# A change to a kernel

A Trainium2 kernel in raw Bass. Each change is traced through the code before it is run; then its result is given, and at the end why.

## The inputs

From the reference program:

~~~python
D_MODEL = 1024
BATCH = 1
SEQ = 256
DEPTH = 4
CHUNK = 64
QBLOCK = 128
ROPE_THETA = 10000.0
NORM_EPS = 1e-6
N_MIXERS = 3
A_HEADS = 8
A_QK_DIM = 64
A_V_DIM = 2 * A_QK_DIM
A_WIDTH = A_HEADS * A_V_DIM
A_QK_WIDTH = A_HEADS * 2 * A_QK_DIM
A_IN = 2 * A_QK_WIDTH + A_WIDTH + A_WIDTH
B_WIDTH = D_MODEL
B_CONV = 31
B_IN = 3 * B_WIDTH
C_HEADS = 8
C_NOPE = 128
C_ROPE = 64
C_QK = C_NOPE + C_ROPE
C_V = 128
C_Q_LORA = 256
C_KV_LORA = 128
C_WIDTH = C_HEADS * C_V
C_IN = C_Q_LORA + C_KV_LORA + C_ROPE + C_WIDTH
N_A = (DEPTH + 2) // 3
N_B = (DEPTH + 1) // 3
N_C = DEPTH // 3
DEPTH_2 = 2
N_EVEN = (DEPTH_2 + 1) // 2
N_ODD = DEPTH_2 // 2
N_Q_HEADS = 8
N_KV_HEADS = 2
HEAD_DIM = 64
Q_GROUP = N_Q_HEADS // N_KV_HEADS
WINDOW = 128
ATTN_BLOCK = 128
ALIBI_MAX = 8.0
CONV_WIDTH_B = D_MODEL // 2
CONV_GROUPS_B = 8
CONV_K_B = 3
Q_DIM = N_Q_HEADS * HEAD_DIM
KV_DIM = N_KV_HEADS * HEAD_DIM
EVEN_IN = Q_DIM + 2 * KV_DIM + 3 * CONV_WIDTH_B
EVEN_MIX = Q_DIM + CONV_WIDTH_B
def setup_inputs(seed=0):
    out = dict(first_inputs(seed))
    for name, value in second_inputs(seed + 1).items():
        if name != "x":
            out[name + "_2"] = value
    return out
def setup_inputs(seed=0):
    import zlib
    import numpy as np
    out = dict(_drawn_inputs(seed))
    spreads = {}
    factors = {'a_norm_g': 3.728,
     'a_q_norm_g': 4.632,
     'a_k_norm_g': 5.767,
     'a_sub_norm_g': 5.764,
     'b_norm_g': 5.924,
     'b_b_in': 8.0,
     'b_conv_b': 8.0,
     'b_ln_g': 8.0,
     'b_ln_b': 8.0,
     'c_norm_g': 5.523,
     'c_cq_norm_g': 8.0,
     'c_ckv_norm_g': 8.0,
     'c_q_norm_g': 8.0,
     'c_k_norm_g': 7.915,
     'norm_mix_2': 3.826,
     'norm_ffn_2': 21.504,
     'hy_q_gain_2': 64.0,
     'hy_k_gain_2': 64.0,
     'hy_sinks_2': 43.152,
     'rg_conv_b_2': 30.162,
     'rg_gate_a_b_2': 64.0,
     'rg_gate_x_b_2': 64.0}
    for name, (base, spread) in spreads.items():
        noise = np.random.default_rng([zlib.crc32(name.encode()), seed]).standard_normal(out[name].shape)
        drawn = base * np.exp(spread * noise) if base else spread * noise
        out[name] = __import__('jax').numpy.asarray(drawn.astype(out[name].dtype))
    for name, factor in factors.items():
        out[name] = (out[name] * factor).astype(out[name].dtype)
    return out
~~~

## The kernel

This version passes the check below. Parts that the changes do not touch are left out, as marked.

~~~python
from contextlib import ExitStack
import numpy as np
import concourse.bass as bass
from concourse import mybir
ALU = mybir.AluOpType
ACT = mybir.ActivationFunctionType
F32 = mybir.dt.float32
F32R = mybir.dt.float32r
I32 = mybir.dt.int32
U32 = mybir.dt.uint32
AX = mybir.AxisListType.X
P = 128
SEQ = 256
TILES = SEQ // P
D = 1024
KC = D // P
# ... lines 17 to 34 left out
FF_STEP = 512
# ... lines 36 to 39 left out
SPLIT = 3
# ... lines 41 to 53 left out
N_ROWS = 64
# ... lines 55 to 65 left out
def columns(inputs):
    rows = np.zeros((N_ROWS, D), np.float32)
    for name, (row, n, width) in VECTOR_ROWS.items():
# ... lines 69 to 72 left out
def constants(inputs):
    half = A_QK // 2
# ... lines 75 to 81 left out
    parts = {
# ... lines 83 to 93 left out
    at, col = {}, 0
    for name, a in parts.items():
        at[name] = (col, a.shape[1])
        col += a.shape[1]
    return np.ascontiguousarray(np.concatenate(list(parts.values()), axis=1).astype(np.float32)), at
class Banks:
    SHORT, LONG = 0, 4
    def __init__(self):
        self.turns = {0: 0, 4: 0}
        self.at = {}
        self.order = {}
        self.in_parts = {}
        self.ticks = {}
    def plan(self, name, ring=0, parts=False):
        n = self.turns[ring]
        self.turns[ring] += 1
        self.at[name] = (ring + n % 4, n // 4)
        self.order[name] = len(self.order)
        if parts:
            self.in_parts[name] = len(self.in_parts)
    def again(self, name, before):
        bank, use = self.at[before]
        self.at[name] = (bank, use + 1)
class Steps:
    def __init__(self, eng, sem):
        self.eng, self.sem, self.done = eng, sem, 0
    def link(self, instruction):
        self.done = self.done + 1
        instruction.then_inc(self.sem, 1)
        self.eng.wait_ge(self.sem, self.done)
def attention_order(layer):
    order = []
    for s in range(ITEMS + 5):
        if s < ITEMS:
            order.append(("scores", s))
        if 0 <= s - 2 < ITEMS:
            order.append(("weights", s - 2))
        if 0 <= s - 3 < ITEMS:
            order.append(("values", s - 3))
        g = (s - 8) // GROUP
        if s >= 8 and (s - 8) % GROUP == 0:
            order.append(("output", g))
# ... lines 136 to 139 left out
def a_order():
    order = []
    for n, u in enumerate(A_FIRST):
        order += [("product", 2 * u), ("product", 2 * u + 1)]
        before = A_FIRST[n - 1]
# ... lines 145 to 155 left out
def a_attention_order():
    order = []
    for s in range(ITEMS + 6):
        order.append(("step", s))
        if s < ITEMS:
            order.append(("scores", s))
        order += [("piece", piece) for piece in A_PIECES.get(s, [])]
        if 0 <= s - 2 < ITEMS:
            order.append(("weights", s - 2))
        if 0 <= s - 3 < ITEMS:
            order.append(("values", s - 3))
        g = (s - 8) // GROUP
        if s >= 8 and (s - 8) % GROUP == 0:
            order.append(("output", g))
    return order
def piece_name(layer, piece):
    kind, u, half, t = piece
# ... lines 173 to 176 left out
def b_order():
    order = []
    for i in range(len(B_PRODUCTS)):
        order.append(("product", i))
        if i % 2 == 1 and 3 <= i < 10:
            order.append(("taps", i // 2 - 1))
    return order
def c_order():
    order = [("low", 0), ("low", 1), ("gate", 0), ("gate", 1), ("lowturn", 0), ("lowturn", 1), ("gate", 2), ("gate", 3)]
    for pair in range(5):
# ... lines 187 to 198 left out
    first, last = [("gates", h) for h in range(4)], [("gates", h) for h in range(4, R_HEADS)]
    return [("x", 0), ("x", 1), ("x", 2)] + first + [("x", 3), ("y", 0)] + last + [("y", 1), ("y", 2), ("y", 3)]
def ffn_order():
    order = []
# ... lines 203 to 213 left out
    order = []
# ... lines 215 to 228 left out
RAW_NORM = {"b": 2, "c": 3, "h": 5, "r": 7}
RAW_NORMS = tuple(RAW_NORM.values())
# ... lines 231 to 233 left out
def plan_banks():
    banks = Banks()
    def norm(n):
        for i in range(2 if n in RAW_NORMS else 0, 4):
            banks.plan(("norm", n, i), parts=n != 1)
    def attention(layer):
        for kind, i in attention_order(layer):
            if kind == "values":
                if i % GROUP == 0:
                    banks.plan((layer, "values", i // GROUP), Banks.LONG)
            else:
                banks.plan((layer, kind, i), parts=kind == "output")
    def a_attention(layer):
        for kind, i in a_attention_order():
            if kind == "step":
                banks.ticks[(layer, i)] = len(banks.order)
            elif kind == "piece":
                if i[2] == 0:
                    banks.plan(piece_name(layer, i), Banks.LONG)
                if i[3] == 1:
                    banks.ticks[(layer,) + i[0:3]] = len(banks.order)
            elif kind == "values":
                if i % GROUP == 0:
                    banks.plan((layer, "values", i // GROUP), Banks.LONG)
            else:
                banks.plan((layer, kind, i), parts=kind == "output")
    def out(layer):
        for i in range(4):
            banks.plan((layer, "out", i), Banks.LONG)
            if layer in RAW_NORM and i == 1:
                for part in range(2):
                    banks.plan(("norm", RAW_NORM[layer], part), parts=True)
    def in_order(layer, order, parts=()):
        for kind, i in order:
            banks.plan((layer, kind, i), parts=kind in parts)
    norm(0)
    in_order("a0", a_order())
    a_attention("a0")
    norm(1)
    for kind, i in b_order():
        banks.plan(("b", kind, i), Banks.LONG if kind == "taps" else Banks.SHORT)
    banks.plan(("b", "sum"), Banks.LONG)
    banks.plan(("b", "squares"), Banks.LONG)
    out("b")
    norm(2)
# ... lines 279 to 281 left out
    norm(3)
    in_order("a1", a_order())
    a_attention("a1")
    norm(4)
    in_order("h", h_order())
    attention("h")
    out("h")
    norm(5)
    for kind, j, t in ffn_order():
        if kind != "down":
            banks.plan(("ffn", kind, j, t), parts=kind == "turn")
    out("ffn")
# ... lines 294 to 300 stand in the diff
    banks.plan("places")
    banks.plan("totals")
    for i in range(2):
        banks.plan(("moe", "first", i), parts=True)
    for kind, j in moe_order():
        if kind != "down":
            banks.plan(("moe", kind, j), parts=kind in ("gather", "turn"))
    for half in range(2):
        banks.plan(("moe", "expert", half), Banks.LONG, parts=True)
    for i in range(2):
        banks.plan(("moe", "scatter", i), Banks.LONG)
# ... lines 312 to 315 left out
class Granule:
    def __init__(self, src, shape, last, step, plain=False):
        self.src, self.shape, self.last, self.step, self.plain = src, shape, last, step, plain
        self.number = 0
# ... lines 320 to 322 left out
def plan_granules(w, banks):
    granules, first = [], {}
    halves = 0
    def rows(a, c0, c1, col, n):
        return packed(a[P * c0:P * c1, col:col + n])
    def halved(a, col, n, tickets):
        nonlocal halves
        halves += 1
        granules.append(Granule(rows(a, 0, 4, col, n), (4, n), halves, banks.order[tickets[0]] - 1))
        granules.append(Granule(rows(a, 4, 8, col, n), (4, n), tickets[1], banks.order[tickets[1]]))
    def in_pieces(a, layer, kind, u):
        nonlocal halves
        halves += 1
        for half, last in ((0, halves), (1, (layer, kind, 2 * u + 1))):
            granules.append(Granule(rows(a, 4 * half, 4 * half + 4, 512 * u, 512), (4, 512), last, banks.ticks[(layer, kind, u, half)] - 1))
    def whole(a, col, n, last, plain=False):
        granules.append(Granule(rows(a, 0, a.shape[0] // P, col, n), (a.shape[0] // P, n), last, banks.order[last], plain))
    def out(layer, a):
        for n in range(2):
            halved(a, 512 * n, 512, [(layer, "out", 2 * n), (layer, "out", 2 * n + 1)])
    for layer in ("a0", "b", "c", "a1", "h", "ffn", "r"):
        first[layer] = len(granules)
# ... lines 345 to 352 left out
        if layer == "b":
            for i, (kind, pair) in enumerate(B_PRODUCTS):
# ... lines 355 to 374 left out
        if layer == "ffn":
            for kind, j, t in ffn_order():
                if kind in ("gate", "up") and t == 0:
                    halved(w[f"ffn_w_{kind}_2"][0], FF_STEP * j, FF_STEP, [(layer, kind, j, 0), (layer, kind, j, 1)])
                if kind == "down":
                    for half in range(2):
                        row = FF_STEP * j + 2 * P * half
                        src = packed(w["ffn_w_down_2"][0][row:row + 2 * P, :])
                        if j == FF_STEPS - 1 and half == 1:
                            granules.append(Granule(src, (2, D), (layer, "out", 3), banks.order[(layer, "out", 3)]))
                        else:
                            halves += 1
                            before = ("up", j + 1, 1) if j < FF_STEPS - 1 else ("turn", j, 1)
                            granules.append(Granule(src, (2, D), halves, banks.order[(layer,) + before]))
        if layer == "r":
            a = w["rg_w_in_2"][0]
            for kind, i in r_order():
                if kind == "gates" and i == 0:
                    gates = [packed(w[f"rg_gate_{g}_w_2"][0].reshape(R_HEADS * P, P)) for g in "ax"]
                    granules.append(Granule(np.concatenate(gates, axis=1), (2 * R_HEADS, P), (layer, "gates", R_HEADS - 1),
# ... lines 395 to 401 stand in the diff
    return granules, first, halves
ARENA = 12320
class Parts:
    def __init__(self, high, low):
        self.high, self.low = high, low
    def __getitem__(self, index):
        return Parts(self.high[index], self.low[index])
    def rearrange(self, pattern, **sizes):
        return Parts(self.high.rearrange(pattern, **sizes), self.low.rearrange(pattern, **sizes))
class Buffers:
    pass
class Core:
    def __init__(self, nc, ctx, w, consts, const_at, out, banks, plan):
        self.nc, self.w, self.consts, self.out = nc, w, consts, out
        self.banks = banks
        self.granules, self.first_granule, self.halves = plan
# ... lines 418 to 425 left out
        self.high = sb("high", [P, SPLIT, GRANULE], F32R)
        self.low = sb("low", [P, SPLIT, GRANULE], F32R)
# ... lines 428 to 430 left out
        self.yT = Parts(sb("yT_high", [P, KC, SEQ], F32R), sb("yT_low", [P, KC, SEQ], F32R))
# ... lines 432 to 444 left out
        self.ident, self.before, self.ones, self.mean = const("ident"), const("before"), const("ones"), const("mean")
# ... lines 446 to 450 left out
        at = 0
        def small(n):
            nonlocal at
            at += n
            return self.small[:, at - n:at]
# ... lines 456 to 479 left out
        assert at <= 672
# ... lines 481 to 494 left out
        self.half_done = sem("half_done")
# ... lines 496 to 540 left out
        self.r_mixed = sem("r_mixed")
        self.r_gated = sem("r_gated")
        self.r_high_ready = sem("r_high_ready")
# ... lines 544 to 561 left out
    def bank(self, name):
        return self.psum[:, self.banks.at[name][0], :]
    def take(self, pe, name, more=0):
        b, use = self.banks.at[name]
        if use > 0:
            pe.wait_ge(self.freed[b], use + more)
    def fill(self, matmul, name):
        matmul.then_inc(self.filled[self.banks.at[name][0]], 1)
    def wait_filled(self, eng, name, more=0):
        b, use = self.banks.at[name]
        eng.wait_ge(self.filled[b], use + 1 + more)
    def release(self, instruction, name):
        instruction.then_inc(self.freed[self.banks.at[name][0]], 1)
    def wait_released(self, eng, name, more=0):
        b, use = self.banks.at[name]
        eng.wait_ge(self.freed[b], use + 1 + more)
# ... lines 578 to 581 left out
    def wait_used(self, eng, last):
        if isinstance(last, int):
            eng.wait_ge(self.half_done, last)
        else:
            self.wait_filled(eng, last)
    def column(self, name, c, row=0):
# ... lines 588 to 617 left out
def ahead(k, eng, name):
    engine = "act" if eng is k.nc.scalar else "dve"
    step = name if isinstance(name, int) else k.banks.order[name]
    while k.split_so_far[engine] < len(k.granules):
        g = k.split_so_far[engine]
        granule = k.granules[g]
        if not granule.plain:
            n = granule.number
            if n >= SPLIT and split_granules(k)[n - SPLIT].step >= step:
                return
            if g >= RAW and k.granules[g - RAW].plain and k.granules[g - RAW].step >= step:
                return
            if engine == "act":
                if n >= SPLIT:
                    k.wait_used(eng, split_granules(k)[n - SPLIT].last)
                k.wait_landed(eng, g)
            split(k, eng, n % SPLIT, g % RAW, granule.shape[0] * granule.shape[1], granule.number)
        k.split_so_far[engine] += 1
def split_granules(k):
    return [granule for granule in k.granules if not granule.plain]
def split(k, eng, slot, raw_slot, n, number):
    high, low, raw = k.high[:, slot, 0:n], k.low[:, slot, 0:n], k.raw[:, raw_slot, 0:n]
    if eng is k.nc.scalar:
        eng.activation(high, raw, ACT.Copy).then_inc(k.high_ready, 1)
    else:
        eng.wait_ge(k.high_ready, number + 1)
        eng.tensor_tensor(low, raw, high.bitcast(F32), ALU.subtract).then_inc(k.low_ready, 1)
def split_first_piece(k, eng):
# ... lines 646 to 648 left out
    for c in range(4):
        high, low, raw = (a[:, 0, n * c:n * (c + 1)] for a in (k.high, k.low, k.raw))
        if eng is k.nc.scalar:
            eng.activation(high, raw, ACT.Copy).then_inc(k.first_high if c < 3 else k.high_ready, 1)
        else:
# ... lines 654 to 657 left out
            eng.tensor_tensor(low, raw, high.bitcast(F32), ALU.subtract).then_inc(k.first_low if c < 3 else k.low_ready, 1)
    k.split_so_far["act" if eng is k.nc.scalar else "dve"] = 1
def wait_split(k, pe, g):
    pe.wait_ge(k.low_ready, k.granules[g].number + 1)
def granule_parts(k, g, c):
    n, slot = k.granules[g].shape[1], k.granules[g].number % SPLIT
    parts = Parts(k.high[:, slot, 0:c * n], k.low[:, slot, 0:c * n])
    return parts.rearrange("p (c n) -> p c n", c=c)
def three_passes(pe, out, lhs, rhs, start, stop):
    pe.matmul(out, lhs.high, rhs.high, start=start, stop=False)
    pe.matmul(out, lhs.high, rhs.low, start=False, stop=False)
    return pe.matmul(out, lhs.low, rhs.high, start=False, stop=stop)
# ... lines 670 to 675 left out
def rope_tables(k, v, steps, tables, gain, tile_tables=True):
    half = A_QK // 2
# ... lines 678 to 683 left out
    steps = k.engine_steps["dve"]
# ... lines 685 to 718 left out
def high_parts(k, act, n, parts):
    gain = NORM_GAIN[n]
    for i in parts:
        name = ("norm", n, i)
        k.wait_filled(act, name)
        for c in (2 * i, 2 * i + 1):
            last = act.activation(k.hT.high[:, c, :], k.bank(name)[:, SEQ * (c % 2):SEQ * (c % 2 + 1)], ACT.Copy,
                                  scale=k.column(gain[0], c, gain[1]))
        last.then_inc(k.part_ready, 1)
def low_parts(k, v, n, parts):
    gain = NORM_GAIN[n]
    for i in parts:
        name = ("norm", n, i)
        k.wait_part(v, name)
        for c in (2 * i, 2 * i + 1):
            last = v.scalar_tensor_tensor(k.hT.low[:, c, :], k.bank(name)[:, SEQ * (c % 2):SEQ * (c % 2 + 1)],
                                          k.column(gain[0], c, gain[1]), k.hT.high[:, c, :].bitcast(F32), ALU.mult, ALU.subtract)
        k.release(last, name)
def half_squares(k, act, layer, half):
    for t in range(TILES):
        k.wait_released(act, (layer, "out", 2 * half + t))
        place = 2 * half + t
        last = act.activation(k.h[:, t, 512 * half:512 * (half + 1)], k.x[:, t, 512 * half:512 * (half + 1)], ACT.Square,
                              scale=float(D) ** -0.5, accum_out=k.half_ms[:, place:place + 1])
        if half == 1:
            last.then_inc(k.ms_ready, 1)
def turn_x(k, pe, n, parts):
    layer = [name for name in RAW_NORM if RAW_NORM[name] == n][0]
    for i in parts:
        k.take(pe, ("norm", n, i))
        for t in range(TILES):
            k.wait_released(pe, (layer, "out", 2 * (i // 2) + t))
        for c in (2 * i, 2 * i + 1):
            for t in range(TILES):
                first = SEQ * (c % 2) + P * t
                last = pe.transpose(k.bank(("norm", n, i))[:, first:first + P], k.x[:, t, P * c:P * (c + 1)], k.ident)
        k.fill(last, ("norm", n, i))
def norm_scalar(k, act, n, x_from):
    if n in RAW_NORMS:
        half_squares(k, act, x_from[0][0], 1)
        high_parts(k, act, n, (2, 3))
        if n not in UNSCALED:
            act.wait_ge(k.rstd_ready, n + 1)
            act.activation(k.h[:, 0, :], k.x[:, 0, :], ACT.Copy, scale=k.rstd[:, 0:1]).then_inc(k.h_ready, 1)
# ... lines 763 to 771 left out
    act.activation(k.h[:, 0, :], k.x[:, 0, :], ACT.Copy, scale=k.rstd[:, 0:1]).then_inc(k.h_ready, 1)
# ... lines 773 to 838 left out
        steps = k.engine_steps["pool"]
# ... lines 840 to 866 left out
def wait_normed(k, pe, parts):
    n, done = k.normed
    for i in range(done, parts):
        k.wait_released(pe, ("norm", n, i))
    k.normed = (n, max(done, parts))
def products(k, pe, names, g, lhs, kc, n, first=0, halves=2, ready=None, turn=None):
    for half in range(halves):
# ... lines 874 to 879 left out
        for t, name in enumerate(names):
            if half == 0:
                k.take(pe, name)
            for c in range(chunks):
                at = half * chunks + c
                if lhs is k.hT:
                    wait_normed(k, pe, at // 2 + 1)
# ... lines 887 to 898 left out
        if half < halves - 1:
            last.then_inc(k.half_done, 1)
# ... lines 901 to 906 left out
    for half in range(2):
# ... lines 908 to 912 left out
def out_tensor(k, pe, layer, ready=None):
    g = k.first_granule[NEXT_LAYER[layer]] - 4
    for n in range(2):
        products(k, pe, [(layer, "out", 2 * n), (layer, "out", 2 * n + 1)], g + 2 * n, k.yT, KC, 512, ready=ready if n == 0 else None,
                 turn=RAW_NORM.get(layer) if n == 1 else None)
NEXT_LAYER = {"a0": "b", "b": "c", "c": "a1", "a1": "h", "h": "ffn", "ffn": "r", "r": "moe"}
def out_scalar(k, act, layer):
    for i, name in enumerate(out_names(layer)):
        ahead(k, act, name)
        if layer in RAW_NORM and i == 1:
            high_parts(k, act, RAW_NORM[layer], (0, 1))
            half_squares(k, act, layer, 0)
def out_vector(k, v, layer):
    for n in range(2):
        for t in range(TILES):
            add_to_x(k, v, (layer, "out", 2 * n + t), t, n)
        if layer in RAW_NORM and n == 0:
            low_parts(k, v, RAW_NORM[layer], (0, 1))
def add_to_x(k, v, name, t, n):
    ahead(k, v, name)
    k.wait_filled(v, name)
    part = k.x[:, t, 512 * n:512 * (n + 1)]
    k.release(v.tensor_tensor(part, part, k.bank(name), ALU.add), name)
# ... lines 936 to 954 left out
    for step, i in attention_order(layer):
# ... lines 956 to 1000 left out
def attention_scalar(k, act, layer, b):
# ... lines 1002 to 1004 left out
    for s in range(ITEMS + 5):
# ... lines 1006 to 1025 left out
        if s >= 8 and (s - 8) % GROUP == 0:
# ... lines 1027 to 1030 left out
            act.activation(k.yT.high[:, n * half:n * (half + 1), P * t:P * (t + 1)], src, ACT.Copy).then_inc(k.part_ready, 1)
    out_scalar(k, act, layer)
def attention_vector(k, v, layer, b):
    steps = k.engine_steps["dve"]
# ... lines 1035 to 1125 left out
def a_piece(k, pe, layer, piece):
    kind, u, half, t = piece
# ... lines 1128 to 1137 left out
    for c in range(4):
        at = 4 * half + c
        last = three_passes(pe, k.bank(name), lhs[:, at, P * t:P * (t + 1)], w[:, c, :], at == 0, at == KC - 1)
    if half == 1:
        k.fill(last, name)
    elif t == 1:
        last.then_inc(k.half_done, 1)
def a_tensor(k, pe, j):
    b, layer = a_buffers(k, j), f"a{j}"
# ... lines 1147 to 1165 left out
    layer = f"a{j}"
# ... lines 1167 to 1169 left out
    for step, i in a_attention_order():
# ... lines 1171 to 1212 left out
    b, layer = a_buffers(k, j), f"a{j}"
    for kind, i in a_order():
        name = (layer, kind, i)
        bank = k.bank(name)
# ... lines 1217 to 1255 left out
    layer = f"a{j}"
# ... lines 1257 to 1298 left out
def a_attention_vector(k, v, j, b):
    layer = f"a{j}"
    steps = k.engine_steps["dve"]
    probs, weights, turned = attention_buffers(k)
    base = ITEMS * ATTENTIONS[layer]
    for s in range(ITEMS + 5):
# ... lines 1305 to 1326 left out
        if s >= 7 and (s - 7) % GROUP == 0 and g < 4:
# ... lines 1328 to 1343 left out
            v.wait_ge(steps.sem, steps.done)
# ... lines 1345 to 1365 left out
    b, layer = a_buffers(k, j), f"a{j}"
    steps = k.engine_steps["dve"]
# ... lines 1368 to 1402 left out
def rotate_raw(k, v, steps, squares, cos, sin, b, out, name):
    half = A_QK // 2
# ... lines 1405 to 1412 left out
    v.wait_ge(steps.sem, steps.done)
# ... lines 1414 to 1416 left out
    half = A_QK // 2
# ... lines 1418 to 1428 left out
def a_pool(k, pool, j):
    b, layer = a_buffers(k, j), f"a{j}"
    k.wait_filled(pool, ("norm", 3 * j, 3))
# ... lines 1432 to 1435 left out
    steps = k.engine_steps["pool"]
# ... lines 1437 to 1458 left out
    b.padded = k.carve(KC, CONV_TAPS - 1 + SEQ)
# ... lines 1460 to 1471 left out
def b_pool(k, pool):
    b = b_buffers(k)
    k.wait_filled(pool, ("norm", 1, 3))
    for pair in range(4):
        if pair >= 2:
            k.wait_filled(pool, ("b", "taps", pair - 2))
        for half in range(2):
# ... lines 1479 to 1512 left out
def b_scalar(k, act):
    b = b_buffers(k)
    for i, (kind, pair) in enumerate(B_PRODUCTS):
# ... lines 1516 to 1522 left out
        for half in range(2):
# ... lines 1524 to 1533 left out
    for c in range(KC + 1):
# ... lines 1535 to 1538 left out
        if c >= 1:
            act.wait_ge(k.b_gated, c)
            act.activation(k.yT.high[:, c - 1, :], b.squares[:, c - 1, :], ACT.Copy).then_inc(k.b_high_ready, 1)
    out_scalar(k, act, "b")
def b_vector(k, v):
    b = b_buffers(k)
    steps = k.engine_steps["dve"]
# ... lines 1546 to 1551 left out
        for half in range(2):
# ... lines 1553 to 1559 left out
    def taps(pair):
        for tap in range(TENSOR_TAPS, CONV_TAPS):
            if tap == NEXT_GATE and pair < 3:
                gate(pair + 1)
            for half in range(2):
                c = 2 * pair + half
                window, weight = b.padded[:, c, tap:tap + SEQ], k.column("b_conv_w", c, tap)
                if tap > TENSOR_TAPS:
                    v.wait_ge(steps.sem, steps.done - 1)
# ... lines 1569 to 1576 left out
        for half in range(2):
            c = 2 * pair + half
            v.wait_ge(steps.sem, steps.done - 1 + half)
# ... lines 1580 to 1582 left out
        v.sem_inc(k.freed[k.banks.at[name][0]], 1)
    gate(0)
    for pair in range(4):
# ... lines 1586 to 1590 left out
    for c in range(KC):
        v.tensor_tensor(b.conv[:, c, :], b.conv[:, c, :], k.bank(("b", "sum"))[:, 0:SEQ], ALU.subtract).then_inc(k.b_mean_gone, 1)
    v.wait_ge(k.b_mean_gone, KC)
    v.sem_inc(k.freed[k.banks.at[("b", "sum")][0]], 1)
# ... lines 1595 to 1626 left out
    b.low, b.q = a[:, 0:1024].rearrange("p (s n) -> p s n", s=2), a[:, 0:1024].rearrange("p (s n) -> p s n", s=2)
# ... lines 1628 to 1637 left out
        bank = k.bank(name)
# ... lines 1639 to 1672 left out
def c_scalar(k, act):
# ... lines 1674 to 1676 left out
    steps = k.engine_steps["act"]
    for kind, i in c_order():
        name = ("c", kind, i)
        bank = k.bank(name)
# ... lines 1681 to 1683 left out
        if kind in ("low", "q", "kv"):
            parts = {
# ... lines 1686 to 1700 left out
            if kind == "kv":
                heads = bank.rearrange("p (h n) -> p h n", h=2)
                dst = b.v[:, i % 2, 256 * (i // 2):256 * (i // 2 + 1)].rearrange("p (h n) -> p h n", h=2)
                act.activation(dst, heads[:, :, C_NOPE:], ACT.Copy).then_inc(k.c_v_ready, 1)
# ... lines 1705 to 1707 left out
        if kind == "lowturn":
# ... lines 1709 to 1712 left out
            act.activation(b.kropeT[C_ROPE:P, 1, tile], bank[C_ROPE:P, 3 * P:4 * P], ACT.Copy).then_inc(k.part_ready, 1)
# ... lines 1714 to 1723 left out
def c_vector(k, v):
    b = c_buffers(k)
    steps = k.engine_steps["dve"]
# ... lines 1727 to 1731 left out
    for kind, i in c_order():
        name = ("c", kind, i)
        bank = k.bank(name)
# ... lines 1735 to 1760 left out
        if kind == "q":
# ... lines 1762 to 1771 left out
            v.sem_inc(k.freed[k.banks.at[name][0]], 1)
# ... lines 1773 to 1787 left out
def rope_one(k, v, steps, bank, root, cos, sin, b, out):
    half = C_ROPE // 2
# ... lines 1790 to 1794 left out
    v.wait_ge(steps.sem, steps.done)
# ... lines 1796 to 1818 left out
    b.padded = k.carve(4, H_TAPS - 1 + SEQ)
# ... lines 1820 to 1850 left out
def h_scalar(k, act):
# ... lines 1852 to 1854 left out
    for kind, i in h_order():
        name = ("h", kind, i)
        bank = k.bank(name)
# ... lines 1858 to 1872 left out
        if kind == "kturn":
            act.activation(b.kT[0:H_DIM, 0, tile], bank[0:H_DIM, 0:P], ACT.Copy)
            k.release(act.activation(b.kT[H_DIM:P, 1, tile], bank[H_DIM:P, 0:P], ACT.Copy), name)
    ahead(k, act, ("h", "scores", 0))
    attention_scalar(k, act, "h", b)
def h_vector(k, v):
    b = h_buffers(k)
    steps = k.engine_steps["dve"]
    pad = H_TAPS - 1
    v.memset(b.kT[:, :, :], 0.0).then_inc(k.cleared, 1)
    steps.link(v.memset(b.padded[:, :, 0:pad], 0.0))
    n = 0
    for kind, i in h_order():
        name = ("h", kind, i)
        bank = k.bank(name)
        ahead(k, v, name)
        if kind in ("q", "kv"):
# ... lines 1890 to 1901 left out
            if kind == "q":
                for side in range(2):
                    out = b.q[:, i, :].rearrange("p (j s d) -> p j s d", s=2, d=H_DIM)[:, :, side, :]
                    heads = slice(4 * side, 4 * side + 4)
# ... lines 1906 to 1910 left out
        if kind == "value":
            k.wait_released(v, ("h", "shift", i))
            k.wait_filled(v, name)
            k.release(v.tensor_tensor(b.padded[:, 2 * i:2 * i + 2, pad:], bank.rearrange("p (c t) -> p c t", c=2),
                                      b.shift[:, i, :].rearrange("p (c t) -> p c t", c=2), ALU.mult), name)
            k.wait_released(v, name)
            for tap in range(H_TAPS):
                for c in (2 * i, 2 * i + 1):
                    window, weight = b.padded[:, c, tap:tap + SEQ], k.column("hy_conv_w_2", c, tap)
# ... lines 1920 to 1923 left out
        if kind == "gate":
            k.wait_filled(v, name)
            mixed, chunks = b.conv[:, 2 * i:2 * i + 2, :], slice(4 + 2 * i, 6 + 2 * i)
            steps.link(v.tensor_tensor(mixed, bank.rearrange("p (c t) -> p c t", c=2), mixed, ALU.mult))
            steps.link(v.tensor_copy(k.yT.high[:, chunks, :], mixed))
            k.release(v.tensor_tensor(k.yT.low[:, chunks, :], mixed, k.yT.high[:, chunks, :].bitcast(F32), ALU.subtract), name)
# ... lines 1930 to 1943 left out
def hidden_parts(k):
    return k.yT.rearrange("p c n -> p (c n)")[:, 0:2 * FF_STEP].rearrange("p (t n) -> p t n", t=2)
def ffn_tensor(k, pe):
    b = ffn_buffers(k)
    g = k.first_granule["ffn"]
    for kind, j, t in ffn_order():
# ... lines 1950 to 1953 left out
        if kind == "turn":
            k.wait_released(pe, ("ffn", "up", j, t))
            k.take(pe, name)
            for c in range(4):
                last = pe.transpose(k.bank(name)[:, P * c:P * (c + 1)], b.hidden[:, t, P * c:P * (c + 1)], k.ident)
            k.fill(last, name)
        if kind == "down":
            for t in range(TILES):
                k.wait_released(pe, ("ffn", "turn", j, t))
            for half in range(2):
                first, final = j == 0 and half == 0, j == FF_STEPS - 1 and half == 1
                wait_split(k, pe, g)
                w = granule_parts(k, g, 2)
                for n in range(2):
                    for t in range(TILES):
                        out = ("ffn", "out", 2 * n + t)
                        if first:
                            k.take(pe, out)
                        for c in range(2):
                            at = P * (2 * half + c)
                            last = three_passes(pe, k.bank(out), b.hiddenT[:, t, at:at + P], w[:, c, 512 * n:512 * (n + 1)],
                                                first and c == 0, final and c == 1)
                        if final:
                            k.fill(last, out)
                if not final:
                    last.then_inc(k.half_done, 1)
                g += 1
def ffn_scalar(k, act):
    b = ffn_buffers(k)
    for kind, j, t in ffn_order():
# ... lines 1984 to 1992 left out
        if kind == "turn":
            k.wait_filled(act, name)
            act.activation(b.hiddenT.high[:, t, :], k.bank(name), ACT.Copy).then_inc(k.part_ready, 1)
    out_scalar(k, act, "ffn")
def ffn_vector(k, v):
    b = ffn_buffers(k)
    for kind, j, t in ffn_order():
# ... lines 2000 to 2010 left out
        if kind == "turn":
            k.wait_part(v, name)
            k.release(v.tensor_tensor(b.hiddenT.low[:, t, :], k.bank(name), b.hiddenT.high[:, t, :].bitcast(F32), ALU.subtract), name)
    out_vector(k, v, "ffn")
def r_buffers(k):
    k.reset_arena()
    b = Buffers()
    b.padded = k.carve(KC, R_TAPS - 1 + SEQ)
    b.conv = k.carve(KC, SEQ)
    b.keep = k.carve(KC, SEQ)
    b.take = k.carve(KC, SEQ)
    b.gelu = k.carve(KC, SEQ)
# ... lines 2023 to 2025 left out
def r_tensor(k, pe):
    b = r_buffers(k)
    g = k.first_granule["r"]
    for kind, i in r_order():
        name = ("r", kind, i)
        if kind in ("x", "y"):
            channel_product(k, pe, name, g)
            g += 1
        else:
            if i == 0:
                k.wait_landed(pe, g)
                w = k.raw[:, g % RAW, :].rearrange("p (g h n) -> p g h n", g=2, h=R_HEADS)
                g += 1
            pe.wait_ge(k.r_conv_ready, i + 1)
            k.take(pe, name)
# ... lines 2041 to 2047 stand in the diff
    act.activation(k.router_parts.high[:, :, :], k.router[:, :, :], ACT.Copy).then_inc(k.router_high_ready, 1)
    def x(i):
        name = ("r", "x", i)
        ahead(k, act, name)
        k.wait_filled(act, name)
        k.release(act.activation(b.padded[:, 2 * i:2 * i + 2, R_TAPS - 1:], k.bank(name).rearrange("p (c t) -> p c t", c=2),
                                 ACT.Copy), name)
    def gates(heads):
        for i in heads:
            name = ("r", "gates", i)
            bank = k.bank(name)
# ... lines 2059 to 2061 left out
            k.release(act.activation(b.take[:, i, :], bank[:, SEQ:2 * SEQ], ACT.Sigmoid, bias=k.column("rg_gate_x_b_2", i)), name)
# ... lines 2063 to 2069 left out
        for c in heads:
            act.wait_ge(k.r_root_in, c + 1)
            act.activation(b.root[:, c, 1:], b.keep[:, c, 1:], ACT.Sqrt).then_inc(k.r_root_ready, 1)
    for i in range(3):
        x(i)
    gates(range(4))
    act.wait_ge(k.r_decay_ready, 1)
    decays(range(4))
    x(3)
    roots(range(4))
    ahead(k, act, ("r", "y", 0))
    gates(range(4, R_HEADS))
# ... lines 2082 to 2096 stand in the diff
    v.tensor_tensor(k.router_parts.low[:, :, :], k.router[:, :, :], k.router_parts.high[:, :, :].bitcast(F32), ALU.subtract)\
     .then_inc(k.router_low_ready, 1)
    steps = k.engine_steps["dve"]
    pad = R_TAPS - 1
    v.tensor_scalar(k.negdecay, k.decay, -1.0, None, ALU.mult).then_inc(k.r_decay_ready, 1)
    steps.link(v.memset(b.padded[:, :, 0:pad], 0.0))
    def conv(pair):
        ahead(k, v, ("r", "x", pair))
        k.wait_released(v, ("r", "x", pair))
        for tap in range(R_TAPS):
            for c in (2 * pair, 2 * pair + 1):
                window, weight = b.padded[:, c, tap:tap + SEQ], k.column("rg_conv_w_2", c, tap)
# ... lines 2109 to 2116 left out
    def root_inputs(heads):
        for c in heads:
            v.wait_ge(k.r_decays, c + 1)
            square = b.padded[:, c, 0:SEQ]
            steps.link(v.tensor_tensor(square, b.decay[:, c, :], b.decay[:, c, :], ALU.mult))
            v.scalar_tensor_tensor(b.keep[:, c, :], square, 1.0, b.keep[:, c, :], ALU.add, ALU.mult).then_inc(k.r_root_in, 1)
            v.tensor_tensor(b.conv[:, c, :], b.conv[:, c, :], b.take[:, c, :], ALU.mult).then_inc(steps.sem, 1)
            steps.done += 1
        v.wait_ge(steps.sem, steps.done)
    def scans(heads):
        for c in heads:
            v.wait_ge(k.r_root_ready, c + 1)
# ... lines 2129 to 2140 stand in the diff
    conv(2)
    v.wait_ge(k.r_conv_ready, 6)
    root_inputs(range(4))
    conv(3)
    v.wait_ge(k.r_conv_ready, KC)
    ahead(k, v, ("r", "y", 0))
    scans(range(4))
# ... lines 2148 to 2161 stand in the diff
def moe_buffers(k):
    k.reset_arena()
    b = Buffers()
    b.placed = k.carve(TILES, SLOTS)
    b.silu = k.carve(2, FF_STEP)
    b.hidden = k.carve(2, FF_STEP)
    b.logits = b.hidden[:, 0, 0:SEQ]
    free = k.hT.rearrange("p c n -> p (c n)")
    b.out = free[:, 0:D]
    b.unplaced = free.high[:, D:D + TILES * P].rearrange("p (t q) -> p t q", t=TILES)
    b.hiddenT = hidden_parts(k)
    b.tokens = k.yT.rearrange("p c n -> p (c n)")[:, 2 * FF_STEP:].rearrange("p (c n) -> p c n", c=KC)
# ... lines 2174 to 2185 left out
def table_entry(k, eng, i):
    at = k.work[0:1, i:i + 1] if isinstance(i, int) else k.work[0:1, bass.ds(i, 1)]
    return eng.value_load(at, min_val=0, max_val=N_EXPERTS - 1)
def round_granules():
    order, granules, halves = moe_order(), [], 0
    for index, (kind, j) in enumerate(order):
        if kind in ("gate", "up"):
            halves += 1
            granules.append((kind, j, 0, halves, index - 1))
            granules.append((kind, j, 1, (kind, j), index))
        if kind == "down":
            for half in range(2):
                if j == FF_STEPS - 1 and half == 1:
                    granules.append((kind, j, half, ("expert", 1), index - 1))
                else:
                    halves += 1
                    granules.append((kind, j, half, halves, index - 1))
    return granules, halves
# ... lines 2204 to 2206 left out
def round_number(k, i, t):
    before = k.granules[-1]
    return before.number + 1 + i + ROUND * t
def load_round(k, sp, t, expert):
    for i, (kind, j, half, _, _) in enumerate(ROUND_GRANULES):
# ... lines 2212 to 2220 left out
def wait_round_used(k, eng, i, t):
    last = ROUND_GRANULES[i][3]
    if isinstance(last, int):
        eng.wait_ge(k.half_done, k.halves + last + ROUND_HALVES * t)
# ... lines 2225 to 2229 left out
def split_round(k, eng, done, index, t):
    while done < ROUND and ROUND_GRANULES[done - SPLIT][4] < index:
        if eng is k.nc.scalar:
            wait_round_used(k, eng, done - SPLIT, t)
        split_one(k, eng, done, t)
        done += 1
    return done
# ... lines 2237 to 2246 left out
def moe_tensor(k, pe):
    b = moe_buffers(k)
    pe.wait_ge(k.router_low_ready, 1)
    k.take(pe, "logits")
    for half in range(2):
        if half == 1:
            turn_x(k, pe, k.to_turn, (2, 3))
        for c in range(4 * half, 4 * half + 4):
            wait_normed(k, pe, c // 2 + 1)
            last = three_passes(pe, k.bank("logits")[0:N_EXPERTS, 0:SEQ], k.router_parts[:, c, :], k.hT[:, c, :], c == 0, c == KC - 1)
    k.fill(last, "logits")
    k.wait_released(pe, "logits")
    k.take(pe, "token logits")
    for t in range(TILES):
        last = pe.transpose(k.bank("token logits")[:, N_EXPERTS * t:N_EXPERTS * (t + 1)], b.logits[0:N_EXPERTS, P * t:P * (t + 1)],
                            k.ident[0:N_EXPERTS, 0:N_EXPERTS])
    k.fill(last, "token logits")
    pe.wait_ge(k.routed, 1)
    k.take(pe, "places")
    k.take(pe, "totals")
    chosen0, chosen1 = k.chosen[:, 0, :], k.chosen[:, 1, :]
    bank = k.bank("places")
    pe.matmul(bank[:, 0:16], k.before, k.chosen.rearrange("p t e -> p (t e)"), start=True, stop=False)
    k.fill(pe.matmul(bank[:, 8:16], k.ones, chosen0, start=False, stop=True), "places")
    bank = k.bank("totals")
    pe.matmul(bank[:, 0:8], k.ones, chosen0, start=True, stop=False)
    k.fill(pe.matmul(bank[:, 0:8], k.ones, chosen1, start=False, stop=True), "totals")
# ... lines 2274 to 2287 left out
def scatter_tensor(k, pe, b, i, t):
    half, tile = i // 2, i % 2
# ... lines 2290 to 2293 left out
    k.take(pe, name, 2 * t)
    cols = slice(512 * half, 512 * (half + 1))
    pe.matmul(k.bank(name), b.unplaced[:, tile, :], b.out.high[:, cols], start=True, stop=False)
    k.fill(pe.matmul(k.bank(name), b.unplaced[:, tile, :], b.out.low[:, cols], start=False, stop=True), name)
def gather_tensor(k, pe, b, name, i, more):
    k.take(pe, name, more)
# ... lines 2300 to 2303 left out
    k.fill(last, name)
def gather_scalar(k, act, b, name, i, more):
    k.wait_filled(act, name, more)
    for c in range(4 * i, 4 * i + 4):
        last = act.activation(b.tokens.high[:, c, :], k.bank(name)[:, P * (c % 4):P * (c % 4 + 1)], ACT.Copy,
                              scale=k.column("norm_ffn_2", c, 1))
    last.then_inc(k.part_ready, 1)
def gather_vector(k, v, b, name, i, more, more_parts):
    k.wait_filled(v, name, more)
    k.wait_part(v, name, more_parts)
    for c in range(4 * i, 4 * i + 4):
        last = v.scalar_tensor_tensor(b.tokens.low[:, c, :], k.bank(name)[:, P * (c % 4):P * (c % 4 + 1)],
                                      k.column("norm_ffn_2", c, 1), b.tokens.high[:, c, :].bitcast(F32), ALU.mult, ALU.subtract)
    k.release(last, name)
def moe_round_tensor(k, pe, b, t, before):
# ... lines 2319 to 2321 left out
    for kind, i in moe_order():
        name = ("moe", kind, i)
        if kind in ("gate", "up"):
            for half in range(2):
# ... lines 2326 to 2334 left out
                for c in range(4):
                    at = 4 * half + c
                    last = three_passes(pe, k.bank(name), b.tokens[:, at, :], w[:, c, :], at == 0, at == KC - 1)
                if half == 0:
                    last.then_inc(k.half_done, 1)
# ... lines 2340 to 2360 left out
        if kind == "down":
            k.wait_released(pe, ("moe", "turn", i), more)
            for half in range(2):
# ... lines 2364 to 2366 left out
                for n in range(2):
# ... lines 2368 to 2370 left out
                    for c in range(2):
                        at = P * (2 * half + c)
# ... lines 2373 to 2376 left out
                if not stop:
                    last.then_inc(k.half_done, 1)
                i_granule += 1
def round_parts(k, i, c):
    slot = round_number(k, i, 0) % SPLIT
    parts = Parts(k.high[:, slot, :], k.low[:, slot, :])
    return parts.rearrange("p (c n) -> p c n", c=c)
def moe_scalar(k, act):
# ... lines 2385 to 2390 left out
    def one_round(t, pipelined):
        more = short_turns(t)
        done = SPLIT
        for index, (kind, i) in enumerate(moe_order()):
            name = ("moe", kind, i)
            done = split_round(k, act, done, index, t)
# ... lines 2397 to 2401 left out
            if kind == "turn":
                k.wait_filled(act, name, more)
                act.activation(b.hiddenT.high[:, i % 2, :], k.bank(name), ACT.Copy).then_inc(k.part_ready, 1)
# ... lines 2405 to 2409 left out
        for half in range(2):
            name = ("moe", "expert", half)
            k.wait_filled(act, name, t)
            act.activation(b.out.high[:, 512 * half:512 * (half + 1)], k.bank(name), ACT.Copy).then_inc(k.part_ready, 1)
# ... lines 2414 to 2424 left out
def moe_vector(k, v):
    b = moe_buffers(k)
    steps = k.engine_steps["dve"]
# ... lines 2428 to 2437 left out
    v.wait_ge(steps.sem, steps.done)
# ... lines 2439 to 2441 left out
    v.wait_ge(steps.sem, steps.done)
# ... lines 2443 to 2451 left out
    bank = k.bank("places")
# ... lines 2453 to 2488 left out
    def scatter(t, expert, i):
        half, tile = i // 2, i % 2
        name = ("moe", "scatter", i)
        k.wait_filled(v, name, 2 * t)
        part = k.x[:, tile, 512 * half:512 * (half + 1)]
        weight = k.weight[:, tile, expert:expert + 1] if isinstance(expert, int) else k.weight[:, tile, bass.ds(expert, 1)]
        k.release(v.scalar_tensor_tensor(part, k.bank(name), weight, part, ALU.mult, ALU.add), name)
    def one_round(t, before, next_expert, next_second, pipelined):
        more, more_parts = short_turns(t), MOE_PARTS * t
        done = SPLIT
        for index, (kind, i) in enumerate(moe_order()):
            name = ("moe", kind, i)
            done = split_round(k, v, done, index, t)
# ... lines 2502 to 2526 left out
        for half in range(2):
# ... lines 2528 to 2547 left out
def build(nc, w, consts, const_at, out, banks, plan, layers=LAYERS):
# ... lines 2549 to 2609 left out
WEIGHTS = ("a_w_in", "a_w_out", "b_w_in", "b_w_out", "c_w_in", "c_w_uq", "c_w_ukv", "c_w_out", "hy_w_in_2", "hy_w_out_2",
# ... lines 2611 to 2616 left out
def pack_experts(gate, up, down):
    weights = np.zeros((N_EXPERTS, ROUND, P, GRANULE), np.float32)
    for e in range(N_EXPERTS):
        for i, (kind, j, half, _, _) in enumerate(ROUND_GRANULES):
            if kind == "down":
                row = FF_STEP * j + 2 * P * half
# ... lines 2623 to 2627 left out
def kernel(**inputs):
# ... lines 2629 to 2636 left out
    banks = plan_banks()
    plan = plan_granules({name: np.asarray(inputs[name]) for name in WEIGHTS}, banks)
# ... lines 2639 to 2652 left out
~~~

## The check

Each version is built for the chip and then run in the instruction-level simulator with its race detector on. The run must end, and the outputs must be finite and agree with the reference within bounds. A version can fail by a data race, a semaphore race, a deadlock, NaN or inf, wrong values, a read of memory that it has not written, or a refusal by the build. The simulator fills memory that was never written with NaN and refuses most reads of bytes that still belong to an earlier tile.

## Change 1, to the kernel above

~~~diff
--- before.py
+++ after.py
@@ -294,7 +294,10 @@
     norm(6)
     for kind, i in r_order():
         banks.plan(("r", kind, i), Banks.LONG if kind == "y" else Banks.SHORT)
-    out("r")
+    for i in range(4):
+        banks.plan(("r", "out", i), Banks.LONG)
+    for part in range(2):
+        banks.plan(("norm", RAW_NORM["r"], part), parts=True)
     norm(7)
     banks.plan("logits")
     banks.plan("token logits")
@@ -395,7 +398,12 @@
                                             banks.order[(layer, "gates", R_HEADS - 1)], True))
                 if kind in ("x", "y"):
                     whole(a, D * (kind == "x") + 2 * P * i, 2 * P, (layer, kind, i))
-            out(layer, w["rg_w_out_2"][0])
+            a, step = w["rg_w_out_2"][0], banks.order[(layer, "out", 3)]
+            for half in range(2):
+                for n in range(2):
+                    last = (layer, "out", 2 * n + 1) if half == 1 else halves + 1
+                    halves += half == 0
+                    granules.append(Granule(rows(a, 4 * half, 4 * half + 4, 512 * n, 512), (4, 512), last, step + n * half))
     first["moe"] = len(granules)
     for before, granule in zip(granules, granules[1:]):
         granule.number = before.number + (not before.plain)
@@ -2041,7 +2049,23 @@
             for gate in range(2):
                 last = pe.matmul(k.bank(name)[:, SEQ * gate:SEQ * (gate + 1)], w[:, gate, i, :], b.conv[:, i, :], start=True, stop=True)
             k.fill(last, name)
-    out_tensor(k, pe, "r", k.r_mixed)
+    for at, (half, n) in enumerate(((0, 0), (0, 1), (1, 0), (1, 1))):
+        wait_split(k, pe, g + at)
+        pe.wait_ge(k.r_mixed, 2 * (half + 1))
+        w = granule_parts(k, g + at, 4)
+        for t in range(TILES):
+            name = ("r", "out", 2 * n + t)
+            if half == 0:
+                k.take(pe, name)
+            for c in range(4):
+                row = 4 * half + c
+                last = three_passes(pe, k.bank(name), k.yT[:, row, P * t:P * (t + 1)], w[:, c, :], row == 0, row == KC - 1)
+            if half == 1:
+                k.fill(last, name)
+            elif t == 1:
+                last.then_inc(k.half_done, 1)
+            if (half, n, t) == (1, 1, 0):
+                turn_x(k, pe, RAW_NORM["r"], (0, 1))
 def r_scalar(k, act):
     b = r_buffers(k)
     act.wait_ge(k.router_landed, 16)
@@ -2082,15 +2106,20 @@
     decays(range(4, R_HEADS))
     ahead(k, act, ("r", "y", 2))
     roots(range(4, R_HEADS))
-    for pair in range(4):
-        name = ("r", "y", pair)
-        k.wait_filled(act, name)
-        k.release(act.activation(b.gelu[:, 2 * pair:2 * pair + 2, :], k.bank(name).rearrange("p (c t) -> p c t", c=2),
-                                 ACT.Gelu_apprx_tanh), name)
-    for c in range(KC):
-        act.wait_ge(k.r_gated, c + 1)
-        act.activation(k.yT.high[:, c, :], b.padded[:, c, 0:SEQ], ACT.Copy).then_inc(k.r_high_ready, 1)
-    out_scalar(k, act, "r")
+    for pairs in ((0, 1), (2, 3)):
+        for pair in pairs:
+            name = ("r", "y", pair)
+            k.wait_filled(act, name)
+            k.release(act.activation(b.gelu[:, 2 * pair:2 * pair + 2, :], k.bank(name).rearrange("p (c t) -> p c t", c=2),
+                                     ACT.Gelu_apprx_tanh), name)
+        for pair in pairs:
+            two = slice(2 * pair, 2 * pair + 2)
+            act.wait_ge(k.r_gated, pair + 1)
+            act.activation(k.yT.high[:, two, :], b.padded[:, two, 0:SEQ], ACT.Copy).then_inc(k.r_high_ready, 1)
+    ahead(k, act, ("r", "out", 3))
+    ahead(k, act, ("norm", RAW_NORM["r"], 0))
+    half_squares(k, act, "r", 0)
+    high_parts(k, act, RAW_NORM["r"], (0, 1))
 def r_vector(k, v):
     b = r_buffers(k)
     v.wait_ge(k.router_high_ready, 1)
@@ -2129,12 +2158,21 @@
             steps.link(v.tensor_tensor(b.conv[:, c, :], b.conv[:, c, :], b.root[:, c, :], ALU.mult))
             v.tensor_tensor_scan(b.padded[:, c, 0:SEQ], b.decay[:, c, :], b.conv[:, c, :], 0.0, ALU.mult, ALU.add).then_inc(steps.sem, 1)
             steps.done += 1
-    def gated(c):
-        k.wait_released(v, ("r", "y", c // 2))
-        v.tensor_tensor(b.padded[:, c, 0:SEQ], b.padded[:, c, 0:SEQ], b.gelu[:, c, :], ALU.mult).then_inc(k.r_gated, 1)
-    def low(c):
-        v.wait_ge(k.r_high_ready, c + 1)
-        v.tensor_tensor(k.yT.low[:, c, :], b.padded[:, c, 0:SEQ], k.yT.high[:, c, :].bitcast(F32), ALU.subtract).then_inc(k.r_mixed, 1)
+    def gated(pair):
+        two = slice(2 * pair, 2 * pair + 2)
+        k.wait_released(v, ("r", "y", pair))
+        v.tensor_tensor(b.padded[:, two, 0:SEQ], b.padded[:, two, 0:SEQ], b.gelu[:, two, :], ALU.mult).then_inc(k.r_gated, 1)
+    def low(pair):
+        two = slice(2 * pair, 2 * pair + 2)
+        v.wait_ge(k.r_high_ready, pair + 1)
+        v.tensor_tensor(k.yT.low[:, two, :], b.padded[:, two, 0:SEQ], k.yT.high[:, two, :].bitcast(F32), ALU.subtract)\
+         .then_inc(k.r_mixed, 1)
+    def mixed(pairs):
+        v.wait_ge(steps.sem, steps.done)
+        for pair in pairs:
+            gated(pair)
+        for pair in pairs:
+            low(pair)
     conv(0)
     steps.link(v.memset(b.root[:, :, 0:1], 1.0))
     conv(1)
@@ -2148,14 +2186,13 @@
     ahead(k, v, ("r", "gates", 4))
     root_inputs(range(4, R_HEADS))
     ahead(k, v, ("r", "y", 2))
+    mixed((0, 1))
     scans(range(4, R_HEADS))
-    v.wait_ge(steps.sem, steps.done)
-    for c in range(KC + 1):
-        if c < KC:
-            gated(c)
-        if c >= 1:
-            low(c - 1)
-    out_vector(k, v, "r")
+    mixed((2, 3))
+    for i in range(3):
+        add_to_x(k, v, ("r", "out", i), i % 2, i // 2)
+    low_parts(k, v, RAW_NORM["r"], (0, 1))
+    add_to_x(k, v, ("r", "out", 3), 1, 1)
 SLOTS = P
 CAP = float(SLOTS)
 N_WORK = 2 + N_EXPERTS
~~~

### Trace

1. The diff, hunk by hunk.
 - plan_banks: the r layer no longer uses `out("r")`. The order becomes out 0, 1, 2, 3 (ring LONG), then norm 7 parts 0 and 1 (ring SHORT). Formerly the two norm parts came after out 1.
 - plan_granules: the four out granules are now (half 0, n 0), (half 0, n 1), (half 1, n 0), (half 1, n 1), with new `last` and `step` values.
 - r_tensor: an explicit loop replaces `out_tensor`. It uses `r_mixed` at 2 and 4, `half_done`, the banks of out 0 to 3, and `turn_x` before out 3.
 - r_scalar: gelu and casts go by halves, `r_gated` and `r_high_ready` count pairs, and `out_scalar` gives way to two `ahead` calls, `half_squares` and `high_parts`.
 - r_vector: `gated` and `low` work on pairs, and `mixed` is introduced.
 - r_vector tail: `mixed((0, 1))` moves before the second scans, and `out_vector` is replaced by three adds, `low_parts` and a fourth add.

2. Order numbers. Let out 0 have order K. `plan` gives `len(self.order)`, so out 1 = K+1, out 2 = K+2, out 3 = K+3, norm 7 part 0 = K+4, part 1 = K+5. The four outs take four successive turns in LONG, so they have four distinct banks.

3. Granule values. `step = banks.order[(layer, "out", 3)]` = K+3. Let halves be H before the loop.
 - g0 (half 0, n 0): last H+1, step K+3.
 - g1 (half 0, n 1): last H+2, step K+3.
 - g2 (half 1, n 0): last (out, 1), step K+3.
 - g3 (half 1, n 1): last (out, 3), step K+3+1 = K+4.
 
 Does `last` agree with the tensor engine? Its loop increments `half_done` at t == 1 for half 0, n 0 and then n 1, giving H+1 and H+2. It fills out 1 at (1, 0, t 1) and out 3 at (1, 1, t 1). These match, and two halves are still counted.

4. Pair semaphores. `low(0)` and `low(1)` bring `r_mixed` to 2, which covers chunks 0 to 3, the rows of half 0. Pairs 2 and 3 bring it to 4 for rows 4 to 7. `gated(pair)` is the (pair+1)th increment of `r_gated`, and the scalar side waits `pair + 1`. `low` reads `padded` after `r_high_ready`, whose increment follows the wait on `r_gated`, so the write by `gated` has completed. Closed.

5. Can `mixed((0, 1))` lock against the scalar engine? It waits for the release of y 0, which comes from the gelu after `roots(range(4, R_HEADS))`. Those roots wait on `r_root_in`, incremented by `root_inputs(range(4, R_HEADS))`, which the vector engine issues before `mixed((0, 1))`. The scans of heads 4 to 7 come later and nothing in the first half waits for them. `mixed` begins with `v.wait_ge(steps.sem, steps.done)`, so the scans of heads 0 to 3 have landed. No cycle here.

6. Transposes and x. `turn_x(k, pe, 7, (0, 1))` waits for the release of out 0 and out 1, and reads columns 0 to 511. The adds of out 2 and out 3 write columns 512 to 1023, so the bytes are disjoint. It sits after the fill of out 2, and the adds of out 0 and 1 need only the (1, 0) pass. That order alone makes no cycle.

7. Which engine splits g3, and when? The tensor loop calls `wait_split(k, pe, g + at)`, that is `pe.wait_ge(k.low_ready, k.granules[g].number + 1)`. With g0's number m, g3 needs `low_ready` at m+4. The low half is made by the vector engine in `split`, reached through `ahead`. `ahead` stops when `n >= SPLIT and split_granules(k)[n - SPLIT].step >= step`. With SPLIT = 3, g3's predecessor m+3-3 = m is g0, whose step is K+3. The numbers are consecutive because none of the four is plain.

8. Scalar side. `ahead(k, act, ("r", "out", 3))` has step K+3. g0, g1 and g2 follow y 1, y 2 and y 3, whose steps are below K, so these three are split by then. For g3, K+3 >= K+3 returns. Then `ahead(k, act, ("norm", RAW_NORM["r"], 0))` has step K+4; K+3 >= K+4 is false, so the high half of g3 is made after `wait_used` on H+1. The raw-slot condition concerns a plain granule only and can merely return earlier. The scalar side covers g3.

9. Vector side, by hand. The printed tail is `for i in range(3): add_to_x(...)`, then `low_parts`, then `add_to_x` for out 3.
 - add out 0: `ahead` step K. g0, g1 and g2 pass; g3: K+3 >= K, return.
 - add out 1: step K+1. g3: K+3 >= K+1, return. It waits for the fill of out 1, done in the (1, 0) pass with g2.
 - add out 2: step K+2. g3: K+3 >= K+2, return. It then executes `k.wait_filled(v, name)` for out 2.
 
 Even step K+3 at out 3 would return. No vector call names norm 7 part 0 in this tail, and `low_parts` has no `ahead`.

10. Does anything else raise `low_ready` to m+4? Its increments are in the vector branch of `split` and in `split_first_piece`, both on the vector engine. The expert-round splits come in moe_vector, after r_vector on the same queue. The vector queue is strict FIFO by the Trainium skill, so nothing behind a blocked wait can run.

11. The cycle. Out 2 is filled only in pass at = 3, (half 1, n 1, t 0), whose first instruction waits for `low_ready` >= m+4. That increment needs the vector engine to issue g3's split. The vector engine stands at `wait_filled` for out 2 and has not issued it. The scalar engine can finish its own part, but it then waits for norm 7 part 0, filled by the `turn_x` after the blocked pass. All three stop, independent of timing.

12. Remaining places, briefly. `k.to_turn`, used in moe_tensor, may be set in the left-out lines of `products`, which r no longer calls; it cannot be settled here and lies later. The waits for the first three round splits lie in left-out lines too. New operands such as `padded[:, two, 0:SEQ]` are 3-D with a partition dim and sit in SBUF; legal. The bits of each out bank start with `row == 0` and stop at `KC - 1`, and each out has its own bank.

13. Weighing. The stall at g3's low half is certain on every schedule and comes before anything in moe. Races in the printed parts were not found. The forecast is a hang: the tensor engine waiting on `low_ready`, the vector engine on the fill of out 2.

Verdict before the run: it deadlocks (chance of passing: 4 in 100).

### Result

The version deadlocked.

~~~text
DeadlockException: Deadlock detected!
simulate(): machine quiescent with 30 timeline(s) still parked — deadlock:
  core 0 I-11387: parked on SemWait { wait: SyncWait { sync_type: semaphore, id: 126, ant_name: Some("filled_4"), wait_mode: sem_ge_imm, wait_value: Some(16), wait_reg: None }, receive_overhead_ns: 7 }
  core 0 I-14019: parked on SemWait { wait: SyncWait { sync_type: semaphore, id: 122, ant_name: Some("filled_0"), wait_mode: sem_ge_imm, wait_value: Some(84), wait_reg: None }, receive_overhead_ns: 8 }
[cut]
~~~

## Trying a fix

Steps 9 to 11 found this fault. The SemWait on filled_4 >= 16 is likely the vector's wait for out 2, and filled_0 >= 84 likely the scalar's for norm 7 part 0; the rest is cut. The vector needs the scalar's norm-step ahead call before its adds.

~~~diff
--- before.py
+++ after.py
@@ -2190,4 +2190,5 @@
     scans(range(4, R_HEADS))
     mixed((2, 3))
+    ahead(k, v, ("norm", RAW_NORM["r"], 0))
     for i in range(3):
         add_to_x(k, v, ("r", "out", i), i % 2, i // 2)
~~~

K+3 >= K+4 is false, so the vector issues g3's low half before it waits for any fill. It waits for the scalar's high half, which needs only pass 0 and the finished casts; that order also protects g0's slot. No count changes. A stale k.to_turn, or a wait of the first expert round in left-out lines, could still fail, but the printed chain closes. Chance of passing: 83 in 100.

The patched version passed the check.

The run confirms that one `ahead` call cures the hang in the simulator; the patched version was not run on a chip. "needs only pass 0 and the finished casts" is false: before g3's high half the scalar also calls `k.wait_landed(eng, g)`. The call is needed only before the add of out 2, so the adds of out 0 and 1 give up some freedom. Which wait belongs to which engine was a guess.

## Why change 1 failed

`ahead` returns while `split_granules(k)[n - SPLIT].step >= step`, so each engine that splits must call it with a larger step than that of the slot's previous granule, before its first wait that cannot end until the new granule has been multiplied. Such a wait may be on a bank filled from that granule, as the vector's wait for out 2 is, or on something the tensor engine does only later, as the scalar's wait for norm 7 part 0 is. The rule comes from the code.

Before the change, `halved` gave the first out granule `banks.order[tickets[0]] - 1`, that is K-1, so the vector's call at out 0 already passed the test and split the fourth.

A chip would hang on the same semaphores (not run).

The trace in hindsight. Steps 7 to 11 decided it, and they hold: the slot reuse, the scalar's comparison at K+4, the vector's K to K+3, and the resulting cycle. Step 10 rested on left-out lines for where the expert-round splits run; the message does not contradict it. The doubts of step 12, `k.to_turn` and the first round splits, play no part in the stall, and the patched version changes neither, so its pass shows that they do not fail the check.

To carry over. When a change reorders the granules or gives them new `step` values, check for each engine that splits them that some `ahead` call with a step larger than that of the slot's previous granule is issued before that engine's first wait that depends, directly or through later work of the tensor engine, on the granule put into the reused slot.
